# Network with sparse, stick-breaking and differential attention, gated recurrence and feed-forward blocks

A Trainium2 kernel in Tile, and a series of changes to it. Each change is traced through the code, then its result is given.

The body first records every engine operation through `Plan`, which notes the tiles an operation reads and writes and the box of rows and columns it touches. `order` then places the operations and gives each tile one of a fixed number of buffers of its tag (`w4`, `w2`, `w1`, `sm`, `pa` and the weight tags). Weight slabs are streamed in halves by `take` and `fetch`, TensorE multiplies them into `pa` PSUM banks, and ScalarE and VectorE move the results to SBUF, often split into a high and a low part. The attention and recurrence stages are generators in `bg`, which `spin` advances between the projection matmuls. Their order follows from the recorded accesses to shared tiles; for a PSUM tile the recorded box is the whole tile.

## The inputs

The reference program's inputs, by name, type and shape:

~~~text
x: float32 [1, 256, 1024]
c: float32 [1, 1024]
positions: int32 [1, 256]
w_mod: float32 [2, 1024, 6144]
b_mod: float32 [2, 6144]
w_in_even: float32 [1, 1024, 2500]
w_out_even: float32 [1, 1024, 1024]
w_in_odd: float32 [1, 1024, 3072]
lam_q1: float32 [1, 64]
lam_k1: float32 [1, 64]
lam_q2: float32 [1, 64]
lam_k2: float32 [1, 64]
subln_g: float32 [1, 128]
w_out_odd: float32 [1, 1024, 1024]
ln_mix_g: float32 [2, 1024]
ln_mix_b: float32 [2, 1024]
w_gate: float32 [2, 1024, 2816]
w_up: float32 [2, 1024, 2816]
w_down: float32 [2, 2816, 1024]
ln_ffn_g: float32 [2, 1024]
ln_ffn_b: float32 [2, 1024]
meta_tokens_2: float32 [16, 1024]
lb_param_2: float32 [2, 1024]
attn_norm_w_2: float32 [1, 1024]
w_in_2: float32 [1, 1024, 9216]
hgrn_norm_w_2: float32 [1, 128]
conv_w_2: float32 [1, 3, 1024]
w_out_2: float32 [1, 1024, 1024]
ffn_norm_w_2: float32 [1, 1024]
w_up_2: float32 [1, 1024, 5632]
ffn_conv_w_2: float32 [1, 3, 2816]
ffn_conv_b_2: float32 [1, 2816]
w_down_2: float32 [1, 2816, 1024]
final_norm_w_2: float32 [1024]
~~~

## The kernel

This version passes the check below. Parts that the changes do not touch are left out, as marked.

~~~python
import math
from contextlib import ExitStack
import concourse.bass as bass
import concourse.tile as tile
from concourse import mybir
from concourse._compat import with_exitstack
F32 = mybir.dt.float32
F32R = mybir.dt.float32r
I32 = mybir.dt.int32
U8 = mybir.dt.uint8
BF16 = mybir.dt.bfloat16
AF = mybir.ActivationFunctionType
ALU = mybir.AluOpType
AX = mybir.AxisListType
D = 1024
S = 256
KD = 8
NM = 16
NF = 22
FF = 2816
SL = 2048
ALPHA = 4.0 ** 0.25
LN_EPS = 1e-5
EPS = 1e-6
LAM0 = 0.8 - 0.6 * math.exp(-0.3)
NEG = -1.0e30
_V = {}
# ... lines 28 to 33 left out
NV = _n
_C = {}
_n = 0
for _name, _w in (("ident", 128), ("tn", 128), ("neg1", 128), ("inv1024", 128),
                  ("causal", 128), ("strict", 128), ("inv", 1), ("sgn", 1)):
    _C[_name] = _n
    _n += _w
NCST = _n
MOD_ORDER = []
for _l in range(2):
    for _p in (0, 3):
        MOD_ORDER += [(_l, _p + i, k) for k in range(8) for i in range(2)]
        MOD_ORDER += [(_l, _p + 2, k) for k in range(8)]
HOLD = 800.0
LAG = 300
XLAG = 600
BIAS = {'topk': 75, 'dsa': 75, 'sb': 0, 'diff': 0, 'diffo': -275, 'hgrn': 75, 'fetch': 0}
SPIN = [3, 3, 3]
AHEAD = 1
BUFS = {'w4': 19, 'w2': 6, 'w1': 11, 'sm': 16, 'stage': 3, 'mst': 3, 'whi': 6, 'wlo': 6}
NST = 6
W0 = 1
W1 = 2
EACT = 2
WHOLE = 7
ORDER = 0
KORDER = [4, 5, 6, 7, 0, 1, 2, 3] if ORDER == 0 else list(range(8))
SPARE = {'pa': 0, 'w2': 2, 'sm': 6}
class View:
    def __init__(self, name, ap, chain=()):
        self.name, self.sample, self.chain = name, ap, chain
    def _next(self, op, *args, **kw):
        return View(self.name, getattr(self.sample, op)(*args, **kw), self.chain + ((op, args, kw),))
    def __getitem__(self, key):
        return self._next("__getitem__", key)
    def rearrange(self, *args, **kw):
        return self._next("rearrange", *args, **kw)
    def bitcast(self, dt):
        return self._next("bitcast", dt)
    def to_broadcast(self, shape):
        return self._next("to_broadcast", shape)
    @property
    def shape(self):
        return self.sample.shape
    @property
    def dtype(self):
        return self.sample.dtype
    def resolve(self, base):
        for op, args, kw in self.chain:
            base = getattr(base, op)(*args, **kw)
        return base
class Plan:
    HOP = 300.0
    SETS = {AF.Exp: "natural_log_exp_and_others", AF.Ln: "natural_log_exp_and_others", AF.Silu: "silu_and_others",
            AF.Sin: "silu_and_others", AF.Sigmoid: "sigmoid_and_others", AF.Sqrt: "sqrt_and_others"}
    SWITCH = 200
    BACKLOG = 4000.0
    PATIENCE = {'DVE': 150.0, 'ACT': 300.0}
    BLEND = 0.06
    TICK = 10240 / 3
    WARM = 3060.0
    SELF = {"PE": 0.0, "ACT": 150.0, "DVE": 130.0, "POOL": 130.0, "SP": 0.0, "AQ": 0.0, "PQ": 0.0}
    class Engine:
        def __init__(self, plan, name, eng):
            self._p, self._n, self._e = plan, name, eng
        def __getattr__(self, op):
            fn = getattr(self._e, op)
            def call(*args, **kw):
                self._p.record(self._n, op, fn, args, kw)
            return call
# ... lines 104 to 121 left out
    def buffers(self, pool, tag, width, n):
        self.bufs[tag] = [lambda i=i: pool.tile([128, width], F32, name=f"{tag}_{i}", tag=f"{tag}_{i}", bufs=1)
                          for i in range(n)]
        self.form[tag] = self.bufs[tag][0]()
    def tile(self, tag, width, dt=F32, label=""):
        name = f"{label}.{len(self.tiles)}"
        self.tiles[name] = [tag, None, []]
        v = View(name, self.form[tag])
        if mybir.dt.size(dt) != 4:
            v = v.bitcast(dt)
        v = v[:, :width]
        return v if dt == F32 or mybir.dt.size(dt) != 4 else v.bitcast(dt)
    @staticmethod
    def box(ap):
        t = ap.tensor
        row = 1
        for v in t.shape[1:]:
            row *= v
        if ap.space == bass.MemoryType.PSUM:
            return (0, 128, 0, row)
        dims = ap.ap
        p0, f0 = divmod(ap.offset, row)
        f1 = f0 + 1
        for st, n in dims[1:]:
            f1 += st * (n - 1)
        return (p0, p0 + dims[0][1], f0, f1)
    def cost(self, eng, op, writes, reads):
        def size(ap):
            n = 1
            for v in ap.shape[1:]:
                n *= v
            return n
        n = max(size(a) for a in writes + reads)
        if op == "dma_start":
            a = (writes + reads)[0]
            return a.shape[0] * size(a) * 4 / 360.0 + 60.0
        if eng == "PE":
            n = size(writes[0])
            if op == "transpose":
                return 110.0
            if reads[0].dtype == F32:
                return max(214.0, 4 * n / 2.4 + 5) / (2 if reads[0].shape[0] == 64 else 1)
            return (n if n >= 256 or reads[0].dtype == BF16 else 4 * n) / 2.4 + 2.5
        if eng == "ACT":
            ptr = sum(list(a.shape[1:]) == [1] for a in reads[1:])
            src = 53.0 if reads[0].space == bass.MemoryType.PSUM else 94.0
            return src + n * 0.833 + 93.0 * ptr + (90.0 if len(writes) > 1 else 0.0)
        if eng == "POOL":
            return 100.0 + n * 2.2
        sb = all(a.space != bass.MemoryType.PSUM for a in writes + reads)
        if op == "reciprocal":
            return 66.0 + n * 6.5
        fast = sb and op in ("tensor_copy", "tensor_scalar")
        ptr = sum(a.shape[1:] == (1,) or list(a.shape[1:]) == [1] for a in reads[1:]) if "scalar" in op else 0
        return 66.0 + 64.0 * ptr + n * (0.52 if fast else 1.04)
    def record(self, eng, op, fn, args, kw):
        writes, reads = [], []
        for i, a in enumerate(args):
            if isinstance(a, View):
                (writes if i == 0 else reads).append(a)
        for k, a in kw.items():
            if isinstance(a, View):
                (writes if k in ("out", "accum_out") else reads).append(a)
        idx = len(self.ops)
        deps = set()
        mine = []
        for lst, w in ((reads, False), (writes, True)):
            for a in lst:
                name = a.name
                b = self.box(a.sample)
                if self.tiles[name][1] is None:
                    assert w, (op, name)
                    self.tiles[name][1] = idx
                if idx not in self.tiles[name][2][-1:]:
                    self.tiles[name][2].append(idx)
                if name not in mine:
                    mine.append(name)
                h = self.hist.setdefault(name, [])
                keep = []
# ... lines 201 to 222 left out
    def order(self):
# ... lines 224 to 267 left out
        while done < n:
# ... lines 269 to 372 left out
            for e in engs:
                if wait[e]:
                    nxt = min(nxt, max(wait[e][0][0], free[e]))
            assert nxt < float("inf"), "no operation can be placed"
            now = max(nxt, now + 1e-6)
# ... lines 378 to 382 left out
        def real(a):
            if not isinstance(a, View):
                return a
            if a.name not in made:
                made[a.name] = self.bufs[self.tiles[a.name][0]][slot[a.name]]()
            return a.resolve(made[a.name])
# ... lines 389 to 394 left out
def kernel_body(ctx, tc, io, out):
# ... lines 396 to 399 left out
    V, G, A, T = run.vector, run.gpsimd, run.scalar, run.tensor
    cpool = ctx.enter_context(tc.tile_pool(name="consts", bufs=1))
    pool = ctx.enter_context(tc.tile_pool(name="work", bufs=1))
    psum = ctx.enter_context(tc.tile_pool(name="psum", bufs=1, space=bass.MemoryType.PSUM))
    HW = 1024
# ... lines 405 to 413 left out
    def const(name, w, dt=F32):
        run.buffers(cpool, name, w * mybir.dt.size(dt) // 4, 1)
        return run.tile(name, w, dt, name)
    def w4(name, dt=F32):
        return run.tile("w4", 1096, dt, name)
    def w4c(name, w, dt=F32):
        return w4(name, dt)[:, :4 * w].rearrange("p (k n) -> p k n", k=4)
    def w2(name, dt=F32):
        return run.tile("w2", 512, dt, name)
    def w1(name, dt=F32):
        return run.tile("w1", 272, dt, name)
    def sm(name, w):
        return run.tile("sm", w, F32, name)
    def bank(name):
        return run.tile("pa", 512, F32, name)
    def gbank(name):
        return run.tile("pa", 512, F32, name)
    class Vec8:
        def __init__(self, name, w, dt=F32, n=8):
            self.t = [w4c(f"{name}{i}", w, dt) for i in range((n + 3) // 4)]
        def __getitem__(self, k):
            return self.t[k // 4][:, k % 4, :]
    def pair(name, w, n=8):
        return Vec8(name + "h", w, F32R, n), Vec8(name + "l", w, F32R, n)
# ... lines 438 to 443 left out
    def C(name, w=128):
        return cst[:, _C[name]:_C[name] + w]
    def VC(name, j, w=1):
        return vec[:, _V[name] + j:_V[name] + j + w]
# ... lines 448 to 464 left out
    def MV(l, part, k, w=1):
        c = 48 * l + 24 * (part // 3)
        if part % 3 == 2:
            return mod[:, c + 16 + k:c + 16 + k + w]
        c += 2 * k + part % 3
        return mod[:, c:c + 1] if w == 1 else mod[:, c:c + 2 * w - 1:2]
    mod_i = [0]
    def mod_chunks(n, lag=0):
        for _ in range(n):
            i = mod_i[0]
            if i >= 96:
                return
            mod_i[0] += 1
            run.bias += lag
            if 4 <= i < 16 and i % 4 < 2:
                if i % 4 == 0:
                    mod_chunks.st = run.tile("stage", SL, F32, "mst2").rearrange("p (c n) -> p c n", c=2)
                    run.sync.dma_start(mod_chunks.st, io["wmod"][i:i + 2].rearrange("c p n -> p c n"))
                st = mod_chunks.st[:, i % 4, :]
            else:
                st = run.tile("mst", 1024, F32, "mst")
                run.sync.dma_start(st, io["wmod"][i])
            V.scalar_tensor_tensor(st, st, 1.0, scb, op0=ALU.mult, op1=ALU.mult, accum_out=raw[:, i:i + 1])
            run.bias -= lag
            if i < 16 and i % 2:
                cols = slice(i - 1, i + 1)
            elif i >= 16 and i % 24 == 15:
                cols = slice(i - 15, i + 1)
            elif i % 24 == 23:
                cols = slice(i - 7, i + 1)
            else:
                continue
            V.tensor_add(mod[:, cols], raw[:, cols], bm[:, cols])
    def mod_upto(n, lag=0):
        mod_chunks(n - mod_i[0], lag)
    plan = []
    def add_plan(name, n, whole=0):
        for i in range(n):
            plan.append((io[name][i], (HW, HW), i < whole))
    def add_down(name):
        for i in range(12):
            plan.append((io[name][i], (HW, HW) if i % 3 == 0 else (768, HW) if i % 3 == 1 else (HW, 768), False))
# ... lines 507 to 520 left out
    def fetch():
        i = len(halves)
        run.bias += BIAS["fetch"]
        fetch_half(i)
        run.bias -= BIAS["fetch"]
    def fetch_half(i):
        src, ws, whole = plan[i // 2]
        if whole:
            w = run.tile("wlo" if i % 2 else "whi", HW, F32, "whole")
# ... lines 530 to 532 left out
        if i % 2 == 0:
            st = run.tile("stage", SL, F32, "stage")
# ... lines 535 to 538 left out
        hi = run.tile("whi", HW, F32R, "whi")[:, :w]
        lo = run.tile("wlo", HW, F32R, "wlo")[:, :w]
# ... lines 541 to 543 left out
    def take():
        i = used[0]
        used[0] += 1
        while len(halves) < min(i + 1 + AHEAD, 2 * len(plan)):
            fetch()
        return halves[i]
    bg = []
    def spin(n=1):
        for _ in range(n):
            while bg:
                try:
                    run.bias += bg[0][1]
                    next(bg[0][0])
                    run.bias -= bg[0][1]
                    break
                except StopIteration:
                    run.bias -= bg[0][1]
                    bg.pop(0)
    def drain():
        while bg:
            spin()
    ALLK = list(range(8))
    def mm3(ps, w, j, X, k, tok, start, stop):
# ... lines 567 to 573 left out
        T.matmul(ps, lo[:, sl], X[0][k][:, tok], start=False, stop=stop, skip_group_check=True)
    def group(X, toks, ks=ALLK, outer=False):
        n = len(toks)
        ws = [take() for _ in range(n)]
        pss = [gbank("ps_g")[:, :t.stop - t.start] for t in toks]
        idx = [(c, k) for k in range(8) for c in range(n)] if outer else [(c, k) for c in range(n) for k in range(8)]
        for c, k in idx:
            mm3(pss[c], ws[c], ks[k], X, ks[k], toks[c], k == 0, k == 7)
        return pss
    def gemm_pair(X):
        ps = gbank("ps_g")
        for c in range(2):
            w = take()
            for k in range(8):
                mm3(ps[:, c * S:(c + 1) * S], w, k, X, k, slice(0, S), k == 0, k == 7)
        return ps
# ... lines 590 to 597 left out
    def split(Xh, Xl, src):
        A.activation(Xh, src, AF.Copy)
        V.tensor_sub(Xl, src, Xh.bitcast(F32))
    def scale_split(Xh, Xl, src, g):
        A.activation(Xh, src, AF.Identity, scale=g)
        V.scalar_tensor_tensor(Xl, src, g, Xh.bitcast(F32), op0=ALU.mult, op1=ALU.subtract)
    def two(ap):
        return ap.rearrange("p (a b) -> p a b", a=2)
    def scores(o, c, left, right, stop=False):
        for a in range(2):
            r = slice(a * 64, a * 64 + 64)
            T.matmul(o[a][:, c, :], left[r], right[r], start=c == 0, stop=stop, skip_group_check=True)
    def root(dst, eps, src=None):
        V.tensor_scalar(dst, dst if src is None else src, 0.0, eps, op0=ALU.max, op1=ALU.add)
        A.activation(dst, dst, AF.Sqrt)
        V.reciprocal(dst, dst)
    class Norm:
        def __init__(self, xa, g1, lv, d=None, sq=None, cut=7):
            self.xa, self.g1, self.lv, self.sq, self.cut = xa, g1, lv, sq, cut
            self.d = d or Vec8("d", S)
# ... lines 618 to 623 left out
        def add(self, k, y):
# ... lines 625 to 654 left out
            if k == 7:
# ... lines 656 to 666 left out
                if self.sq:
                    self.root_sq(p[:, 4:10], st)
        def column(self, c, a, first=False, last=False):
            for t in range(2):
                T.matmul(self.p[:, 2 * c + t:2 * c + t + 1], a[:, t * 128:t * 128 + 128], one1024,
                         start=first and t == 0, stop=last, skip_group_check=True)
        def spread(self, dst, col):
            run.hold = HOLD
            for t in range(2):
                T.transpose(dst[:, t * 128:t * 128 + 128], col[:, t:t + 1].to_broadcast([128, 128]), ident)
            run.hold = 0.0
# ... lines 678 to 714 left out
        def keep(self):
            A.activation(self.rm[:, :S], self.r, AF.Copy)
            A.activation(self.rm[:, S:], self.mr, AF.Copy)
        def normal(self, k):
            V.tensor_mul(self.d[k], self.d[k], self.r)
            V.tensor_sub(self.d[k], self.d[k], self.mr)
        def scaled(self, k, g, ng, off):
            w = w1("lnw")[:, :S]
            A.activation(w, self.mr, AF.Identity, scale=ng, bias=off)
            V.scalar_tensor_tensor(self.d[k], self.d[k], g, self.r, op0=ALU.mult, op1=ALU.mult)
            V.tensor_add(self.d[k], self.d[k], w)
        def fix(self, dst, ps):
            gw = sm("gw", 2)
            A.activation(gw, ps[:, S:S + 2], AF.Copy)
            w = w1("lnw")[:, :S]
            A.activation(w, self.rm[:, S:], AF.Identity, scale=gw[:, 0:1], bias=gw[:, 1:2])
            V.tensor_mul(dst, ps[:, :S], self.rm[:, :S])
            V.tensor_add(dst, dst, w)
# ... lines 733 to 747 left out
    def ln_next(norm, t, X):
        for k in range(8):
            h = w1("lnh")[:, :S]
            norm.normal(k)
            A.activation(h, norm.d[k], AF.Identity, scale=t[:, 16 + k:17 + k], bias=t[:, 2 * k + 1:2 * k + 2])
            split(X[0][k], X[1][k], h)
        norm.keep()
        xa = norm.d
        run.bias += XLAG
        for k in range(8):
            A.activation(xa[k], xa[k], AF.Identity, scale=t[:, 24 + k:25 + k], bias=t[:, 32 + k:33 + k])
        run.bias -= XLAG
        return xa
    ALLT = slice(0, S)
    UT = slice(0, S + 2)
# ... lines 763 to 784 left out
    def rope_parts(ps, n):
        rot = w2("rot")[:, :n * S].rearrange("p (a b) -> p a b", a=n)
        t1 = w2("rt1")[:, :n * S].rearrange("p (a b) -> p a b", a=n)
        for q in range(4):
            s = q ^ 1
            A.activation(rot[q * 32:q * 32 + 32], ps[s * 32:s * 32 + 32], AF.Copy)
        V.tensor_mul(t1, ps, cosT[:, None, :].to_broadcast([128, n, S]))
        V.tensor_mul(rot, rot, sinT[:, None, :].to_broadcast([128, n, S]))
        return t1, rot
    Xf = Vec8("x", S)
    X = (*(pair("x", S) if WHOLE < 10 else (None, None)), Xf)
# ... lines 796 to 844 left out
    def rope_out(ps, dst):
        t1, t2 = rope_parts(two(ps), 2)
        V.tensor_add(two(dst), t1, t2)
# ... lines 848 to 887 left out
    rest = pss[2:]
    def next_pair():
        return rest.pop(0) if rest else gemm_pair(X)
    qd = [w4("qd0"), w4("qd1")]
    def do_qd():
        for i in range(2):
            rope_out(next_pair(), qd[i][:, :512])
            mod_chunks(2, LAG)
            spin(SPIN[0])
    O = pair("o", S)
    def softmax_pair(e, o, nk):
        ms = sm("ms", 2)
        ls = sm("ls", 2)
        V.tensor_reduce(ms, o, axis=AX.X, op=ALU.max)
        V.tensor_scalar(ms, ms, -0.125, None, op0=ALU.mult)
        for a in range(2):
            A.activation(e[:, a, :nk], o[:, a, :], AF.Exp, scale=0.125, bias=ms[:, a:a + 1], accum_out=ls[:, a:a + 1])
        V.reciprocal(ls, ls)
        return ls
    def gen_dsa():
        for t in range(2):
            nk = 128 * (t + 1)
            PT = [w4c(f"pt{t}{i}", S) for i in range(t + 1)]
            for i in range(2):
                o = [two(bank("ps_i")[:, :2 * nk]) for _ in range(2)]
                for c in range(2):
                    scores(o, c, qd[i][:, c * S + t * 128:c * S + t * 128 + 128], kz_d[:, :nk])
                es = []
                for a in range(2):
                    T.matmul(o[a], identb, biasb[:, t, None, :nk].to_broadcast([128, 2, nk]), start=False, stop=True,
                             skip_group_check=True)
                    e = two(w2("e"))
                    ls = softmax_pair(e, o[a], nk)
                    for c in range(2):
                        A.activation(e[:, c, :nk], e[:, c, :nk], AF.Copy, scale=ls[:, c:c + 1])
                    es.append(e)
                for c in range(2):
                    for st in range(t + 1):
                        pt = bank("ps_t")
                        for a in range(2):
                            T.transpose(pt[:, a * 128:a * 128 + 128], es[a][:, c, st * 128:st * 128 + 128], ident)
                        A.activation(PT[st].rearrange("p j (a q) -> p a j q", a=2)[:, :, 2 * i + c, :], two(pt[:, :256]), AF.Copy)
                    yield
            ps = bank("ps_o")
            for st in range(t + 1):
                for a in range(2):
                    T.matmul(ps[a * 64:a * 64 + 64, :].rearrange("p (j q) -> p j q", j=4), vtok[:, st, 0:64],
                             PT[st][:, :, a * 128:a * 128 + 128], start=st == 0, stop=st == t, skip_group_check=True)
            tk = slice(t * 128, t * 128 + 128)
            o = ps.rearrange("p (j q) -> p j q", j=4)
            A.activation(O[0].t[1][:, :, tk], o, AF.Copy)
            V.tensor_sub(O[1].t[1][:, :, tk], o, O[0].t[1][:, :, tk].bitcast(F32))
            yield
    qs, ks = w4c("qsb", S), w4c("ksb", S)
    def do_sb():
        for i in range(2):
            ps = next_pair()
            A.activation(qs[:, 2 * i:2 * i + 2, :], two(ps), AF.Copy, scale=0.125)
            mod_chunks(2, LAG)
            spin(SPIN[0])
        for i in range(2):
            ps = next_pair()
            A.activation(ks[:, 2 * i:2 * i + 2, :], two(ps), AF.Copy)
            mod_chunks(2, LAG)
            spin(SPIN[0])
    vsb = w4("vsb")[:, :1024].rearrange("p (t n) -> p t n", t=2)
    def gemm_tok(X, dst):
        pss = [gbank("ps_v") for _ in range(2)]
        for q in range(4):
            hi, lo = take()
            for t in range(2):
                tk = slice(t * 128, t * 128 + 128)
                for j in range(2):
                    k = q * 2 + j
                    ws = slice(j * 512, j * 512 + 512)
                    if lo is None:
                        T.matmul(pss[t], X[2][k][:, tk], hi[:, ws], start=k == 0, stop=k == 7)
                        continue
                    T.matmul(pss[t], X[0][k][:, tk], hi[:, ws], start=k == 0, stop=False)
                    T.matmul(pss[t], X[1][k][:, tk], hi[:, ws], start=False, stop=False)
                    T.matmul(pss[t], X[0][k][:, tk], lo[:, ws], start=False, stop=k == 7)
            spin(SPIN[1])
        for t in range(2):
            A.activation(dst[:, t, :], pss[t], AF.Copy)
    def gen_sb():
        for j in range(4):
            z = [bank("ps_z") for _ in range(2)]
            for a in range(2):
                r = slice(a * 64, a * 64 + 64)
                T.matmul(z[a][:, 0:256], ks[r, j, 0:128], qs[r, j, :], start=True, stop=False, skip_group_check=True)
            for a in range(2):
                r = slice(a * 64, a * 64 + 64)
                T.matmul(z[a][:, 256:384], ks[r, j, 128:256], qs[r, j, 128:256], start=False, stop=False, skip_group_check=True)
            sp = two(w4("sp")[:, :768])
            for a in range(2):
                T.matmul(z[a][:, 0:512].rearrange("p (b n) -> p b n", b=2)[:, :, 0:128], identb,
                         strib[:, None, :].to_broadcast([128, 2, 128]), start=False, stop=True, skip_group_check=True)
                A.activation(sp[:, a, :], z[a][:, :384], AF.Abs)
            A.activation(sp, sp, AF.Exp, scale=-1.0)
            A.activation(sp, sp, AF.Ln, bias=1.0)
            for a in range(2):
                V.scalar_tensor_tensor(sp[:, a, :], z[a][:, :384], 0.0, sp[:, a, :], op0=ALU.max, op1=ALU.add)
            yield
            w = w4("wsb")
            for a in range(2):
                T.matmul(z[a][:, :384], C("tn"), sp[:, a, :], start=False, stop=False, skip_group_check=True)
                T.matmul(z[a][:, 128:256], C("neg1"), sp[:, a, 256:384], start=False, stop=True, skip_group_check=True)
                A.activation(w[:, a * 384:a * 384 + 384], z[a][:, :384], AF.Exp)
            yield
            ps = bank("ps_o")
            for a in range(2):
                h = 2 * j + a
                T.matmul(ps[a * 64:a * 64 + 64, 0:256], vsb[:, 0, h * 64:h * 64 + 64], w[:, a * 384:a * 384 + 256],
                         start=True, stop=False, skip_group_check=True)
            for a in range(2):
                h = 2 * j + a
                T.matmul(ps[a * 64:a * 64 + 64, 128:256], vsb[:, 1, h * 64:h * 64 + 64],
                         w[:, a * 384 + 256:a * 384 + 384], start=False, stop=True, skip_group_check=True)
            split(O[0][j], O[1][j], ps[:, :256])
            yield
    def do_v():
        gemm_tok(X, vsb)
    if ORDER == 0:
        do_qd()
        bg.append((gen_dsa(), BIAS["dsa"]))
        do_sb()
        do_v()
        bg.append((gen_sb(), BIAS["sb"]))
    elif ORDER == 1:
        do_sb()
        do_v()
        bg.append((gen_sb(), BIAS["sb"]))
        do_qd()
        bg.append((gen_dsa(), BIAS["dsa"]))
    else:
        do_sb()
        do_qd()
        do_v()
        bg.append((gen_sb(), BIAS["sb"]))
        bg.append((gen_dsa(), BIAS["dsa"]))
    while bg:
        spin(3)
        if mod_i[0] < 40:
            mod_chunks(2, LAG)
    mod_upto(40, LAG)
    def out_proj(O, norm, korder):
        pss = group(O, [ALLT] * 4, korder, outer=True)
        for c in range(4):
            norm.add(c, pss[c])
        for c in range(4, 8):
            norm.add(c, group(O, [ALLT], korder)[0])
    lv = ln_vectors(0, "lmg", "lmb", MV(0, 4, 0, 8), MV(0, 3, 0, 8))
    norm = Norm(xa, MV(0, 2, 0, 8), lv)
    out_proj(O, norm, KORDER)
    def ffn_act(Gp, j, gate, up, bias=None):
        sg = w1("sg")[:, :S]
        A.activation(sg, gate, AF.Silu)
        V.tensor_mul(sg, sg, up)
        split(Gp[0][j], Gp[1][j], sg)
    def ffn(norm, lv, mods):
        Gp = pair("g", S, NF)
        pss = group(norm.U, [UT] * 4, outer=True)
        X = pair("x", S)
        xa = ln_next(norm, lv, X)
        for j in range(2):
            f = w2("ff")
            norm.fix(f[:, :S], pss[2 * j])
            norm.fix(f[:, S:], pss[2 * j + 1])
# ... lines 1056 to 1066 left out
        return Gp, xa
    Gp, xa = ffn(norm, lv, 72)
    lv = ln_vectors(0, "lfg", "lfb", MV(1, 1, 0, 8), MV(1, 0, 0, 8))
    norm = Norm(xa, MV(0, 5, 0, 8), lv)
    gemm_down(Gp, norm.add)
    lam = const("lam", 8)
    V.tensor_mul(lam[:, 0:2], VC("lam", 0, 2), VC("lam", 2, 2))
    ps = bank("ps_s")
    T.matmul(ps[:, 0:2], C("inv1024"), lam[:, 0:2], start=True, stop=True)
    A.activation(lam[:, 2:4], ps[:, 0:2], AF.Exp, scale=1024.0)
    V.tensor_sub(lam[:, 4:5], lam[:, 2:3], lam[:, 3:4])
    V.tensor_scalar(lam[:, 5:6], lam[:, 4:5], LAM0, -1.0, op0=ALU.add, op1=ALU.mult)
    nlam = lam[:, 5:6]
    V.tensor_scalar(lam[:, 6:7], VC("slg", 0), 1.0 - LAM0, None, op0=ALU.mult)
    slg = lam[:, 6:7]
    aT = [None] * 8
    def gen_diff(h, qk):
        for t in range(2):
            nk = 128 * (t + 1)
            o = [two(bank("ps_i")[:, :2 * nk]) for _ in range(2)]
            for c in range(2):
                scores(o, c, qk[c][:, 0, t * 128:t * 128 + 128], qk[c][:, 1, :nk])
            es = []
            for a in range(2):
                T.matmul(o[a][:, :, t * 128:nk], identb, causb[:, None, :].to_broadcast([128, 2, 128]), start=False,
                         stop=True, skip_group_check=True)
                e = two(w2("e"))
                es.append((e, softmax_pair(e, o[a], nk)))
            (e0, l0), (e1, l1) = es
            for c in range(2):
                V.tensor_scalar(e1[:, c, :nk], e1[:, c, :nk], l1[:, c:c + 1], nlam, op0=ALU.mult, op1=ALU.mult)
                V.scalar_tensor_tensor(e0[:, c, :nk], e0[:, c, :nk], l0[:, c:c + 1], e1[:, c, :nk], op0=ALU.mult, op1=ALU.add)
            yield
            for c in range(2):
                pt = bank("ps_t")
                for st in range(t + 1):
                    T.transpose(pt[:, st * 128:st * 128 + 128], e0[:, c, st * 128:st * 128 + 128], ident)
                if t == 0:
                    A.activation(aT[h + c][:, 0:128], pt[:, 0:128], AF.Copy)
                else:
                    A.activation(aT[h + c][:, 128:384], pt[:, 0:256], AF.Copy)
                yield
    pss = group(norm.U, [UT] * 4, outer=True)
    X = pair("x", S)
    xa = ln_next(norm, lv, X)
    aTt, kzt = None, None
    for h in range(8):
        if h < 2:
            ps = w2("qkf")
            norm.fix(ps[:, :S], pss[2 * h])
            norm.fix(ps[:, S:], pss[2 * h + 1])
        elif h < 4:
            if h == 2:
                pss = group(X, [ALLT] * 4, outer=True)
            ps = None
        else:
            ps = gemm_pair(X)
        if h % 2 == 0:
            aTt, kzt = w4("aT"), w4("qk")
        aT[h] = aTt[:, (h % 2) * 384:(h % 2) * 384 + 384]
        qk = two(kzt[:, (h % 2) * 512:(h % 2) * 512 + 512])
        if ps is not None:
            t1, t2 = rope_parts(two(ps), 2)
            V.tensor_add(qk, t1, t2)
        else:
            for c in range(2):
                t1, t2 = rope_parts(pss[2 * (h - 2) + c][:, None, :], 1)
                V.tensor_add(qk[:, c, :], t1[:, 0, :], t2[:, 0, :])
        if h % 2 == 0:
            qk0 = qk
        else:
            bg.append((gen_diff(h - 1, (qk0, qk)), BIAS["diff"]))
        if h >= 2:
            spin(SPIN[0])
    O = pair("o", S)
    def gen_diff_out(h, v, c):
        vs = slice(c * 128, c * 128 + 128)
        ps = bank("ps_o")
        for t in range(2):
            for st in range(t + 1):
                T.matmul(ps[:, t * 128:t * 128 + 128], aT[h][:, (t + st) * 128:(t + st) * 128 + 128], v[:, st, vs],
                         start=st == 0, stop=st == t, skip_group_check=True)
        ss = sm("ss", 2)
        o = w2("oo")
        for t in range(2):
            A.activation(o[:, t * 128:t * 128 + 128], ps[:, t * 128:t * 128 + 128], AF.Square, accum_out=ss[:, t:t + 1])
        V.tensor_scalar(ss, ss, 1.0 / 128, None, op0=ALU.mult)
        root(ss, LN_EPS)
        for t in range(2):
            V.tensor_scalar(o[:, 256 + t * 128:384 + t * 128], ps[:, t * 128:t * 128 + 128], ss[:, t:t + 1], None, op0=ALU.mult)
        yield
        pt = bank("ps_t")
        for t in range(2):
            T.transpose(pt[:, t * 128:t * 128 + 128], o[:, 256 + t * 128:384 + t * 128], ident)
        scale_split(O[0][h], O[1][h], pt[:, :S], slg)
        yield
    for half in range(2):
        v = w4("vt")[:, :1024].rearrange("p (t n) -> p t n", t=2)
        gemm_tok(X, v)
        for c in range(4):
            bg.append((gen_diff_out(half * 4 + c, v, c), BIAS["diffo"]))
    drain()
    mod_upto(88, LAG)
    lv = ln_vectors(1, "lmg", "lmb", MV(1, 4, 0, 8), MV(1, 3, 0, 8))
    norm = Norm(xa, MV(1, 2, 0, 8), lv)
    out_proj(O, norm, ALLK)
    Gp, xa = ffn(norm, lv, 96)
    L = S + NM
    R0 = NM - 2
    NR = S + 2
# ... lines 1177 to 1207 left out
    H = Vec8("hh", L)
# ... lines 1209 to 1214 left out
    class Rms:
        def __init__(self, n, w=None, cut=7):
            self.n, self.i, self.w, self.cut = n, 0, w, cut
            self.tiles = [(0, 128), (128, 128)] + ([(n - 32, 32)] if n > S else [])
            self.U = pair("u", n) if w is not None else None
        def add(self, h):
# ... lines 1221 to 1240 left out
            if i == 7:
# ... lines 1242 to 1259 left out
                if self.U:
                    self.r = self.rs
        def column(self, a, first=False, last=False):
            for t, (t0, w) in enumerate(self.tiles):
                T.matmul(self.p[:w, t:t + 1], a[:, t0:t0 + w], one1024, start=first and t == 0, stop=last,
                         skip_group_check=True)
# ... lines 1266 to 1279 left out
    def rms_next(rms, hs, w, X):
        for k in range(8):
            u = w1("u")[:, :rms.n]
            V.scalar_tensor_tensor(u, hs[k], w[:, k:k + 1], rms.r, op0=ALU.mult, op1=ALU.mult)
            split(X[0][k], X[1][k], u)
    M = None
    GA, MB = [None] * 8, [None] * 8
    def gen_hgrn(half, kt, km, q, P, lfm, vt, vm, qm):
# ... lines 1288 to 1296 left out
        su = su[:, 0:16]
        A.activation(su, su, AF.Exp)
        kd = w1("kd")[:, :256].rearrange("p (h c s) -> p h c s", h=4, c=2)
        V.memset(kd, 0.0)
        for c in range(2):
            V.tensor_mul(kd[:, :, c, 0:16], su[:, :, c, :].rearrange("p s h -> p h s"), km)
        yield
        pk = bank("ps_h")
        for h in range(4):
            T.transpose(pk[0:32, h * 128:h * 128 + 128], kd[:, h, 0, :], ident)
        kdt = w2("kdt")
        A.activation(kdt[0:32, :], pk[0:32, :], AF.Copy)
        pa = bank("ps_h")
        for h in range(4):
            for c in range(2):
                T.matmul(pa[0:32, h * 2 + c:h * 2 + c + 1], kd[:, h, 1 - c, :], qm[:, h, c:c + 1], start=True, stop=True,
                         skip_group_check=True)
        am = w1("am")[:, :128].rearrange("p (h n) -> p h n", h=4)
        V.memset(am[0:32], 0.0)
        V.tensor_copy(am[0:32, :, 0:2], pa[0:32, 0:8].rearrange("p (h n) -> p h n", h=4))
        yield
        p0 = bank("ps_h")
        for h in range(4):
            T.matmul(p0[:, h * 128:h * 128 + 128], kdt[0:32, h * 128:h * 128 + 128], vm[0:32, h * 128:h * 128 + 128],
                     start=True, stop=True, skip_group_check=True)
        aux = w4("aux")
        S0 = aux[:, 0:512]
        A.activation(S0, p0, AF.Copy)
        yield
        At = w4c("at", S)
        Ac = aux[:, 512:1024].rearrange("p (h n) -> p h n", h=4)
        Sx = w4c("sx", S)
        V.memset(Sx, 0.0)
        def tiles(t):
            return t.rearrange("p a b -> p (a b)").rearrange("p (q n) -> p q n", n=128)
        def quads(t, hp):
            return t[:, 2 * hp:2 * hp + 2, :].rearrange("p a b -> p (a b)").rearrange("p (a b) -> p a b", b=128)
        for hp in range(2):
            ps = bank("ps_h")
            for a in range(2):
                for t in range(2):
                    tk = slice(t * 128, t * 128 + 128)
                    T.matmul(ps[:, (a * 2 + t) * 128:(a * 2 + t) * 128 + 128], kt[:, 2 * hp + a, tk], q[:, 2 * hp + a, tk],
                             start=True, stop=True, skip_group_check=True)
            V.tensor_mul(quads(At, hp), ps.rearrange("p (a b) -> p a b", b=128), ident[:, None, :].to_broadcast([128, 4, 128]))
            yield
        for lv in range(8):
            B = 1 << lv
            def blk(t):
                return t.rearrange("p h n -> p (h n)").rearrange("p (a c b) -> p a c b", c=2, b=B)
            Pb, Sb, Kb, Qb = blk(P), blk(Sx), blk(kt), blk(q)
            Xt = w4c("xt", S)
            Xb = blk(Xt)
            nb = 1024 // (2 * B)
            A.activation(Xb[:, :, 0, :], Sb[:, :, 0, :], AF.Exp)
            A.activation(Xb[:, :, 1, :], Pb[:, :, 1, :], AF.Exp)
            V.tensor_mul(Xb[:, :, 0, :], Xb[:, :, 0, :], Kb[:, :, 0, :])
            V.tensor_mul(Xb[:, :, 1, :], Xb[:, :, 1, :], Qb[:, :, 1, :])
            if lv < 7:
                V.tensor_add(Sb[:, :, 0, :], Sb[:, :, 0, :], Pb[:, :, 1, B - 1:B].to_broadcast([128, nb, B]))
            V.tensor_add(Pb[:, :, 1, :], Pb[:, :, 1, :], Pb[:, :, 0, B - 1:B].to_broadcast([128, nb, B]))
            yield
            if lv < 7:
                n = 128 - B
                ps = bank("ps_h")[0:n, :].rearrange("p (q i b) -> p q i b", q=8, b=B)
                for h in range(4):
                    for t in range(2):
                        xs = Xt[:, h, t * 128:t * 128 + 128]
                        T.matmul(ps[:, 2 * h + t], xs[:, 0:n], xs.rearrange("p (i c b) -> p c i b", c=2, b=B)[:, 1],
                                 start=True, stop=True, skip_group_check=True)
                V.copy_predicated(tiles(At)[0:n].rearrange("p q (i c b) -> p q c i b", c=2, b=B)[:, :, 1],
                                  msk[0:n, None, lv * 128:lv * 128 + 128].to_broadcast([n, 8, 128]).rearrange(
                                      "p q (i c b) -> p q c i b", c=2, b=B)[:, :, 1], ps)
                yield
            else:
                ps = bank("ps_h")
                for h in range(4):
                    T.matmul(ps[:, h * 128:h * 128 + 128], Xt[:, h, 0:128], Xt[:, h, 128:256], start=True, stop=True,
                             skip_group_check=True)
                A.activation(Ac.rearrange("p h n -> p (h n)"), ps, AF.Copy)
                yield
        A.activation(P, P, AF.Exp)
        V.tensor_mul(P, P, q)
        yield
        for h in range(4):
            j = half * 4 + h
            ps = bank("ps_o")
            hv = slice(h * 128, h * 128 + 128)
            o3 = ps[:, 0:384].rearrange("p (t n) -> p t n", t=3)
            T.matmul(ps[0:32, 256:384], am[0:32, h, :], vm[0:32, hv], start=True, stop=True, skip_group_check=True)
            for t in range(2):
                tk = slice(t * 128, t * 128 + 128)
                T.matmul(ps[:, tk], P[:, h, tk], S0[:, hv], start=True, stop=False, skip_group_check=True)
                if t:
                    T.matmul(ps[:, tk], Ac[:, h, :], vt[:, 0, hv], start=False, stop=False, skip_group_check=True)
                T.matmul(ps[:, tk], At[:, h, tk], vt[:, t, hv], start=False, stop=True, skip_group_check=True)
            ss = sm("ss", 3)
            V.memset(ss[:, 2:3], 1.0)
            o = w2("oo")
            for t, w in ((0, 128), (1, 128), (2, 32)):
                A.activation(o[:w, t * 128:t * 128 + 128], o3[:w, t, :], AF.Square, accum_out=ss[:w, t:t + 1])
            V.tensor_scalar(ss, ss, 1.0 / 128, None, op0=ALU.mult)
            root(ss, EPS)
            for t, w in ((0, 128), (1, 128), (2, 32)):
                V.tensor_scalar(o[:w, t * 128:t * 128 + 128], o3[:w, t, :], ss[:w, t:t + 1], None, op0=ALU.mult)
            yield
            pt = bank("ps_t")
            T.transpose(pt[:, 0:32], o[0:32, 256:384], ident[0:32, 0:32])
            for t in range(2):
                T.transpose(pt[:, 2 + t * 128:130 + t * 128], o[:, t * 128:t * 128 + 128], ident)
            while GA[j] is None:
                yield
            y = w1("ya")[:, :NR]
            V.scalar_tensor_tensor(y, pt[:, :NR], VC("hnw", 0), GA[j], op0=ALU.mult, op1=ALU.mult)
# ... lines 1411 to 1414 left out
    X = None
    for half in range(2):
        kt = w4c("kt", S)
        fs = w4c("fs", L)
        if half == 0:
            pss = group(norm.U, [slice(0, S + 2 + NM)] * 4, outer=True)
            X = pair("x", L)
# ... lines 1422 to 1456 left out
        P = w4c("pp", S)
# ... lines 1458 to 1472 left out
        if M is None:
            M = pair("m", NR)
# ... lines 1475 to 1522 left out
    X = pair("x", NR)
# ... lines 1524 to 1538 left out
    def fin(k, ps):
        h = H[k][:, NM:]
        V.tensor_add(h, h, ps)
        rms.add(h)
        A.activation(hn[k], h, AF.Copy, scale=VC("finw", k))
# ... lines 1544 to 1556 left out
    def chunks(a):
        return np.ascontiguousarray(a.T.reshape(8, 128, -1).transpose(1, 0, 2))
# ... lines 1559 to 1562 left out
    def put(name, a, off=0):
        a = a.reshape(-1, 128).T
        vecs[:, _V[name] + off:_V[name] + off + a.shape[1]] = a
# ... lines 1566 to 1601 left out
    def slabs(cols):
        n = cols.shape[1] // 256
        return np.ascontiguousarray(
            cols.reshape(8, 128, n, 2, 128).transpose(2, 1, 3, 0, 4).reshape(n, 128, SL))
    def tok_slabs(cols):
        n = cols.shape[1] // 512
        return np.ascontiguousarray(
            cols.reshape(2, 4, 128, n, 512).transpose(3, 0, 2, 1, 4).reshape(2 * n, 128, SL))
# ... lines 1610 to 1617 left out
    def inter(*ws):
        return np.concatenate([w.reshape(1024, -1, 1, 128) for w in ws], axis=2).reshape(1024, -1)
# ... lines 1620 to 1647 left out
def kernel(**inputs):
# ... lines 1649 to 1656 left out
    for name, a in arrays.items():
        feed[f"in_{name}_dram"] = a
        io[name] = nc.dram_tensor(f"in_{name}_dram", a.shape, _mybir.dt.from_np(a.dtype), kind="ExternalInput").ap()
    out = nc.dram_tensor("out_0_dram", (1024, 256), F32, kind="ExternalOutput").ap()
# ... lines 1661 to 1665 left out
~~~

## The check

Each version is built for the chip and then run in the instruction-level simulator with its race detector on. The run must end, and the outputs must be finite and agree with the reference within bounds. A version can fail by a data race (a PSUM bank conflict among them), a semaphore race, a deadlock, NaN or inf, wrong values, a read of memory that it has not written, or a refusal by the build. The simulator fills memory that was never written with NaN and refuses most reads of bytes that still belong to an earlier tile. Tile gives a tile its slot at its first write; tiles of one tag take their slots in the order in which the code first writes them, while other ready work may be reordered; a deadlock over slots is found when the kernel is built.

## Change 1, to the kernel above

~~~diff
--- before.py
+++ after.py
@@ -999,8 +999,6 @@
                 h = 2 * j + a
                 T.matmul(ps[a * 64:a * 64 + 64, 0:256], vsb[:, 0, h * 64:h * 64 + 64], w[:, a * 384:a * 384 + 256],
                          start=True, stop=False, skip_group_check=True)
-            for a in range(2):
-                h = 2 * j + a
                 T.matmul(ps[a * 64:a * 64 + 64, 128:256], vsb[:, 1, h * 64:h * 64 + 64],
                          w[:, a * 384 + 256:a * 384 + 384], start=False, stop=True, skip_group_check=True)
             split(O[0][j], O[1][j], ps[:, :256])
~~~

In `gen_sb`, the two `a` loops over the `ps_o` matmuls become one, so each half of `ps` gets its start and its stop matmul back to back. Two things are to be checked: whether the `start=True` matmul for `a=1` leaves the finished sums in `ps[0:64]` intact, and whether each `start=False` matmul into columns 128:256 adds to its own half's first product.

`ps` is one 2 KiB `pa` bank. For `a=0` both matmuls write partitions 0 to 63, which are quadrants 0 and 1; for `a=1` both write 64 to 127, quadrants 2 and 3. The PSUM page of the Trainium skill states that a starting matmul clears written-bits of its bank only in the 32-partition quadrants it writes, and never clears data. The `a=1` start therefore touches neither bits nor sums of `ps[0:64]`.

Within one `a`, the `start=True` matmul writes columns 0:256 and sets their bits. The `start=False` matmul then writes columns 128:256 on the same 64 partitions. `box` returns `(0, 128, 0, row)` for PSUM, so the two accesses conflict, and TensorE completes matmuls in program order. The bits of all 128 columns are set, so the second product is added to the first.

The columns of `w` that are read lie in `a * 384` to `a * 384 + 384`, the range that the `AF.Exp` for this `a` wrote. `split` is recorded after all four matmuls and reads finished sums in both halves.

Verdict: it passes the check.

Result: the version passed the check.

## Change 2, on top of change 1

This one passes the check and is taken as given; later changes start from it.

~~~diff
--- before.py
+++ after.py
@@ -1325,8 +1325,6 @@
         Ac = aux[:, 512:1024].rearrange("p (h n) -> p h n", h=4)
         Sx = w4c("sx", S)
         V.memset(Sx, 0.0)
-        def tiles(t):
-            return t.rearrange("p a b -> p (a b)").rearrange("p (q n) -> p q n", n=128)
         def quads(t, hp):
             return t[:, 2 * hp:2 * hp + 2, :].rearrange("p a b -> p (a b)").rearrange("p (a b) -> p a b", b=128)
         for hp in range(2):
@@ -1355,17 +1353,16 @@
             V.tensor_add(Pb[:, :, 1, :], Pb[:, :, 1, :], Pb[:, :, 0, B - 1:B].to_broadcast([128, nb, B]))
             yield
             if lv < 7:
-                n = 128 - B
-                ps = bank("ps_h")[0:n, :].rearrange("p (q i b) -> p q i b", q=8, b=B)
-                for h in range(4):
-                    for t in range(2):
-                        xs = Xt[:, h, t * 128:t * 128 + 128]
-                        T.matmul(ps[:, 2 * h + t], xs[:, 0:n], xs.rearrange("p (i c b) -> p c i b", c=2, b=B)[:, 1],
-                                 start=True, stop=True, skip_group_check=True)
-                V.copy_predicated(tiles(At)[0:n].rearrange("p q (i c b) -> p q c i b", c=2, b=B)[:, :, 1],
-                                  msk[0:n, None, lv * 128:lv * 128 + 128].to_broadcast([n, 8, 128]).rearrange(
-                                      "p q (i c b) -> p q c i b", c=2, b=B)[:, :, 1], ps)
-                yield
+                for hp in range(2):
+                    ps = bank("ps_h")
+                    for a in range(2):
+                        for t in range(2):
+                            xs = Xt[:, 2 * hp + a, t * 128:t * 128 + 128]
+                            T.matmul(ps[:, (a * 2 + t) * 128:(a * 2 + t) * 128 + 128], xs, xs, start=True, stop=True,
+                                     skip_group_check=True)
+                    V.copy_predicated(quads(At, hp), msk[:, None, lv * 128:lv * 128 + 128].to_broadcast([128, 4, 128]),
+                                      ps.rearrange("p (a b) -> p a b", b=128))
+                    yield
             else:
                 ps = bank("ps_h")
                 for h in range(4):
~~~

## Change 3, on top of change 2

~~~diff
--- before.py
+++ after.py
@@ -929,8 +929,8 @@
                         A.activation(PT[st].rearrange("p j (a q) -> p a j q", a=2)[:, :, 2 * i + c, :], two(pt[:, :256]), AF.Copy)
                     yield
             ps = bank("ps_o")
-            for st in range(t + 1):
-                for a in range(2):
+            for a in range(2):
+                for st in range(t + 1):
                     T.matmul(ps[a * 64:a * 64 + 64, :].rearrange("p (j q) -> p j q", j=4), vtok[:, st, 0:64],
                              PT[st][:, :, a * 128:a * 128 + 128], start=st == 0, stop=st == t, skip_group_check=True)
             tk = slice(t * 128, t * 128 + 128)
~~~

In `gen_dsa`, the loops around the `ps_o` matmuls are swapped, so all `st` steps of one half of `ps` are issued before the other half starts. Two things are to be checked: whether the `start=True` matmul for `a=1` leaves the complete sums in `ps[0:64]` intact, and whether each half still opens with `st=0` and accumulates the `st=1` product onto it.

Each matmul writes `ps[a * 64:a * 64 + 64, :]`: 4 × 128 = 512 fp32 columns, one whole 2 KiB bank, on 64 partitions. `a=0` covers quadrants 0 and 1, `a=1` quadrants 2 and 3. By the PSUM page of the Trainium skill, a start clears the written-bits of the whole bank, but only in the 32-partition quadrants the matmul writes, and the clearing leaves data alone. The `a=1` start falls on quadrants 2 and 3, so the complete sums in `ps[0:64]` keep their values.

The flags still depend on `st` alone: `start=st == 0, stop=st == t`. For `t=0` each half receives one matmul that both starts and stops. For `t=1` the order is `a=0` with `st` 0 and 1, then `a=1` with `st` 0 and 1. In each half `st=0` overwrites and sets the bits of all 512 columns, and `st=1` finds them set and adds.

Every `PT[st]` tile was filled in the preceding `i` loop. The `A.activation` and `V.tensor_sub` that read `o` are recorded after every matmul.

Verdict: it passes the check.

Result: the version passed the check.

## Change 4, on top of change 2

~~~diff
--- before.py
+++ after.py
@@ -929,8 +929,8 @@
                         A.activation(PT[st].rearrange("p j (a q) -> p a j q", a=2)[:, :, 2 * i + c, :], two(pt[:, :256]), AF.Copy)
                     yield
             ps = bank("ps_o")
-            for st in range(t + 1):
-                for a in range(2):
+            for a in range(2):
+                for st in range(t + 1):
                     T.matmul(ps[a * 64:a * 64 + 64, :].rearrange("p (j q) -> p j q", j=4), vtok[:, st, 0:64],
                              PT[st][:, :, a * 128:a * 128 + 128], start=st == 0, stop=st == t, skip_group_check=True)
             tk = slice(t * 128, t * 128 + 128)
@@ -997,10 +997,10 @@
             ps = bank("ps_o")
             for a in range(2):
                 h = 2 * j + a
-                T.matmul(ps[a * 64:a * 64 + 64, 0:256], vsb[:, 0, h * 64:h * 64 + 64], w[:, a * 384:a * 384 + 256],
+                T.matmul(ps[a * 64:a * 64 + 64, 0:256], vsb[:, 0, h * 64:h * 64 + 64], w[:, a * 256:a * 256 + 256],
                          start=True, stop=False, skip_group_check=True)
                 T.matmul(ps[a * 64:a * 64 + 64, 128:256], vsb[:, 1, h * 64:h * 64 + 64],
-                         w[:, a * 384 + 256:a * 384 + 384], start=False, stop=True, skip_group_check=True)
+                         w[:, 512 + a * 128:512 + a * 128 + 128], start=False, stop=True, skip_group_check=True)
             split(O[0][j], O[1][j], ps[:, :256])
             yield
     def do_v():
~~~

`gen_dsa` swaps the loops around its `ps_o` matmuls, and the `ps_o` matmuls of `gen_sb` read `w` at new column offsets. Two things are to be checked: whether the `start=True` matmul for `a=1` in `gen_dsa` leaves `ps[0:64]` intact, and whether the columns of `w` read for each `a` are those its `AF.Exp` activation wrote for that head and key block.

In `gen_dsa`, `a=0` writes partitions 0 to 63 and `a=1` writes 64 to 127. The Trainium skill's PSUM page confines the bits cleared by a start to the quadrants written, and here those are 2 and 3. The sums in `ps[0:64]` survive the swapped loops.

In `gen_sb` the writer is `A.activation(w[:, a * 384:a * 384 + 384], z[a][:, :384], AF.Exp)`. Within each 384 columns, 0:256 hold key block 0 for queries 0 to 255 and 256:384 hold key block 1 for queries 128 to 255. So head `a=0` owns `w` 0:384 and `a=1` owns 384:768.

The readers now use `a * 256` and `512 + a * 128`. For `a=0`, key block 1 reads 512:640, which is head 1, key block 0, queries 128 to 255. For `a=1`, key block 0 reads 256:512: its first 128 columns are head 0's key block 1, the rest are head 1's queries 0 to 127 in place of 128 to 255. All these columns are written, so the values are finite, but `vsb` is multiplied by weights of other heads, blocks and queries, and `split` carries wrong sums into `O`.

Verdict: it gives wrong values.

Result: the version gave wrong values.

~~~text
output 0 (1, 256, 1024): relative error 3.145e-01 (under 2e-2 is asked for); farthest at (0, 200, 426): -7.930116176605225 for 34.85463333129883
~~~

## Change 5, on top of change 2

~~~diff
--- before.py
+++ after.py
@@ -929,8 +929,8 @@
                         A.activation(PT[st].rearrange("p j (a q) -> p a j q", a=2)[:, :, 2 * i + c, :], two(pt[:, :256]), AF.Copy)
                     yield
             ps = bank("ps_o")
-            for st in range(t + 1):
-                for a in range(2):
+            for a in range(2):
+                for st in range(t + 1):
                     T.matmul(ps[a * 64:a * 64 + 64, :].rearrange("p (j q) -> p j q", j=4), vtok[:, st, 0:64],
                              PT[st][:, :, a * 128:a * 128 + 128], start=st == 0, stop=st == t, skip_group_check=True)
             tk = slice(t * 128, t * 128 + 128)
@@ -1078,32 +1078,27 @@
     V.tensor_scalar(lam[:, 6:7], VC("slg", 0), 1.0 - LAM0, None, op0=ALU.mult)
     slg = lam[:, 6:7]
     aT = [None] * 8
-    def gen_diff(h, qk):
+    def gen_diff(h, q, kz):
         for t in range(2):
             nk = 128 * (t + 1)
-            o = [two(bank("ps_i")[:, :2 * nk]) for _ in range(2)]
-            for c in range(2):
-                scores(o, c, qk[c][:, 0, t * 128:t * 128 + 128], qk[c][:, 1, :nk])
-            es = []
-            for a in range(2):
-                T.matmul(o[a][:, :, t * 128:nk], identb, causb[:, None, :].to_broadcast([128, 2, 128]), start=False,
-                         stop=True, skip_group_check=True)
-                e = two(w2("e"))
-                es.append((e, softmax_pair(e, o[a], nk)))
-            (e0, l0), (e1, l1) = es
-            for c in range(2):
-                V.tensor_scalar(e1[:, c, :nk], e1[:, c, :nk], l1[:, c:c + 1], nlam, op0=ALU.mult, op1=ALU.mult)
-                V.scalar_tensor_tensor(e0[:, c, :nk], e0[:, c, :nk], l0[:, c:c + 1], e1[:, c, :nk], op0=ALU.mult, op1=ALU.add)
+            ps = bank("ps_i")
+            o = two(ps[:, :2 * nk])
+            T.matmul(o, q[:, t * 128:t * 128 + 128], two(kz)[:, :, :nk], start=True, stop=False, skip_group_check=True)
+            T.matmul(o[:, :, t * 128:nk], identb, causb[:, None, :].to_broadcast([128, 2, 128]), start=False, stop=True,
+                     skip_group_check=True)
+            e = two(w2("e"))
+            ls = softmax_pair(e, o, nk)
+            V.tensor_scalar(e[:, 1, :nk], e[:, 1, :nk], ls[:, 1:2], nlam, op0=ALU.mult, op1=ALU.mult)
+            V.scalar_tensor_tensor(e[:, 0, :nk], e[:, 0, :nk], ls[:, 0:1], e[:, 1, :nk], op0=ALU.mult, op1=ALU.add)
             yield
-            for c in range(2):
-                pt = bank("ps_t")
-                for st in range(t + 1):
-                    T.transpose(pt[:, st * 128:st * 128 + 128], e0[:, c, st * 128:st * 128 + 128], ident)
-                if t == 0:
-                    A.activation(aT[h + c][:, 0:128], pt[:, 0:128], AF.Copy)
-                else:
-                    A.activation(aT[h + c][:, 128:384], pt[:, 0:256], AF.Copy)
-                yield
+            pt = bank("ps_t")
+            for st in range(t + 1):
+                T.transpose(pt[:, st * 128:st * 128 + 128], e[:, 0, st * 128:st * 128 + 128], ident)
+            if t == 0:
+                A.activation(aT[h][:, 0:128], pt[:, 0:128], AF.Copy)
+            else:
+                A.activation(aT[h][:, 128:384], pt[:, 0:256], AF.Copy)
+            yield
     pss = group(norm.U, [UT] * 4, outer=True)
     X = pair("x", S)
     xa = ln_next(norm, lv, X)
@@ -1119,21 +1114,25 @@
             ps = None
         else:
             ps = gemm_pair(X)
+        q = w1("qh")[:, :S]
         if h % 2 == 0:
-            aTt, kzt = w4("aT"), w4("qk")
+            aTt, kzt = w4("aT"), w4("kz")
+            G.memset(kzt[:, 0:1024], 0.0)
         aT[h] = aTt[:, (h % 2) * 384:(h % 2) * 384 + 384]
-        qk = two(kzt[:, (h % 2) * 512:(h % 2) * 512 + 512])
+        kz = kzt[:, (h % 2) * 512:(h % 2) * 512 + 512]
         if ps is not None:
             t1, t2 = rope_parts(two(ps), 2)
-            V.tensor_add(qk, t1, t2)
+            parts = [(t1[:, c, :], t2[:, c, :]) for c in range(2)]
         else:
+            parts = []
             for c in range(2):
                 t1, t2 = rope_parts(pss[2 * (h - 2) + c][:, None, :], 1)
-                V.tensor_add(qk[:, c, :], t1[:, 0, :], t2[:, 0, :])
-        if h % 2 == 0:
-            qk0 = qk
-        else:
-            bg.append((gen_diff(h - 1, (qk0, qk)), BIAS["diff"]))
+                parts.append((t1[:, 0, :], t2[:, 0, :]))
+        V.tensor_add(q, parts[0][0], parts[0][1])
+        for a in range(2):
+            V.tensor_add(kz[a * 64:a * 64 + 64, a * S:a * S + S], parts[1][0][a * 64:a * 64 + 64],
+                         parts[1][1][a * 64:a * 64 + 64])
+        bg.append((gen_diff(h, q, kz), BIAS["diff"]))
         if h >= 2:
             spin(SPIN[0])
     O = pair("o", S)
~~~

`gen_diff` now handles one head with a full-height matmul against a zero-padded `kz`, queries move to `w1` tiles, and `gen_dsa` swaps its `ps_o` loops. Two things are to be checked: whether each half of `kz` outside the two `tensor_add` writes is zero when read, and whether `w1` and `w2` have slots for the waiting `q` tiles and both `rope_parts` results.

`G.memset(kzt[:, 0:1024], 0.0)` runs at even `h` and covers both heads' 512 columns. Each head then writes only rows `a * 64:a * 64 + 64` of columns `a * S:a * S + S`, within its own 512. The memset, the adds and the matmul on `two(kz)` are recorded in that order on one tile with overlapping boxes. In map `a` the other 64 rows stay zero, so the full-height product sums only that map's rows, as `scores` did by slicing.

Slots, in recorded order: a `q` is last read at the third of its generator's four steps, and `spin(SPIN[0])` advances three steps per `h` from 2. At most four `q` tiles wait at once, against 11 `w1` buffers. At `h` 2 and 3, `parts` holds two `rope_parts` results, four `w2` tiles; at `h=3` one `e` of the first generator is also alive, making five of six. Later `h` need two plus at most one. At most three `kz` tiles wait at once, one more than the `qk` tiles before; with at most four `aT`, four of `X` and two of `xa` that makes no more than 13 of 19 `w4` buffers in this loop. First writes of `w4` and `w1` tiles follow code order, so the earliest unplaced operation finds a buffer of these two tags, and with five of six in use at most, `w2` likely has enough too.

The swapped `gen_dsa` halves lie in separate quadrants, and a start clears bits only in those written.

Verdict: it passes the check.

Result: the version passed the check.

## Change 6, on top of change 2

~~~diff
--- before.py
+++ after.py
@@ -929,8 +929,8 @@
                         A.activation(PT[st].rearrange("p j (a q) -> p a j q", a=2)[:, :, 2 * i + c, :], two(pt[:, :256]), AF.Copy)
                     yield
             ps = bank("ps_o")
-            for st in range(t + 1):
-                for a in range(2):
+            for a in range(2):
+                for st in range(t + 1):
                     T.matmul(ps[a * 64:a * 64 + 64, :].rearrange("p (j q) -> p j q", j=4), vtok[:, st, 0:64],
                              PT[st][:, :, a * 128:a * 128 + 128], start=st == 0, stop=st == t, skip_group_check=True)
             tk = slice(t * 128, t * 128 + 128)
@@ -938,11 +938,17 @@
             A.activation(O[0].t[1][:, :, tk], o, AF.Copy)
             V.tensor_sub(O[1].t[1][:, :, tk], o, O[0].t[1][:, :, tk].bitcast(F32))
             yield
-    qs, ks = w4c("qsb", S), w4c("ksb", S)
+    qz = [w4("qz0"), w4("qz1")]
+    ks = w4c("ksb", S)
+    for i in range(2):
+        G.memset(qz[i], 0.0)
     def do_sb():
         for i in range(2):
-            ps = next_pair()
-            A.activation(qs[:, 2 * i:2 * i + 2, :], two(ps), AF.Copy, scale=0.125)
+            ps = two(next_pair())
+            for c in range(2):
+                for a in range(2):
+                    A.activation(qz[i][a * 64:a * 64 + 64, c * 512 + a * S:c * 512 + a * S + S], ps[a * 64:a * 64 + 64, c, :],
+                                 AF.Copy, scale=0.125)
             mod_chunks(2, LAG)
             spin(SPIN[0])
         for i in range(2):
@@ -971,28 +977,27 @@
             A.activation(dst[:, t, :], pss[t], AF.Copy)
     def gen_sb():
         for j in range(4):
-            z = [bank("ps_z") for _ in range(2)]
-            for a in range(2):
-                r = slice(a * 64, a * 64 + 64)
-                T.matmul(z[a][:, 0:256], ks[r, j, 0:128], qs[r, j, :], start=True, stop=False, skip_group_check=True)
-            for a in range(2):
-                r = slice(a * 64, a * 64 + 64)
-                T.matmul(z[a][:, 256:384], ks[r, j, 128:256], qs[r, j, 128:256], start=False, stop=False, skip_group_check=True)
-            sp = two(w4("sp")[:, :768])
-            for a in range(2):
-                T.matmul(z[a][:, 0:512].rearrange("p (b n) -> p b n", b=2)[:, :, 0:128], identb,
-                         strib[:, None, :].to_broadcast([128, 2, 128]), start=False, stop=True, skip_group_check=True)
-                A.activation(sp[:, a, :], z[a][:, :384], AF.Abs)
-            A.activation(sp, sp, AF.Exp, scale=-1.0)
-            A.activation(sp, sp, AF.Ln, bias=1.0)
-            for a in range(2):
-                V.scalar_tensor_tensor(sp[:, a, :], z[a][:, :384], 0.0, sp[:, a, :], op0=ALU.max, op1=ALU.add)
+            qzj = two(qz[j // 2][:, (j % 2) * 512:(j % 2) * 512 + 512])
+            za, zb = bank("ps_z"), bank("ps_z")
+            T.matmul(two(za), ks[:, j, 0:128], qzj, start=True, stop=False, skip_group_check=True)
+            T.matmul(two(zb[:, :256]), ks[:, j, 128:256], qzj[:, :, 128:256], start=True, stop=False, skip_group_check=True)
+            for ap in (two(za)[:, :, 0:128], two(zb[:, :256])):
+                T.matmul(ap, identb, strib[:, None, :].to_broadcast([128, 2, 128]), start=False, stop=True,
+                         skip_group_check=True)
+            sp = w4("sp")
+            A.activation(sp[:, 0:512], za, AF.Abs)
+            A.activation(sp[:, 512:768], zb[:, :256], AF.Abs)
+            A.activation(sp[:, :768], sp[:, :768], AF.Exp, scale=-1.0)
+            A.activation(sp[:, :768], sp[:, :768], AF.Ln, bias=1.0)
+            V.scalar_tensor_tensor(sp[:, 0:512], za, 0.0, sp[:, 0:512], op0=ALU.max, op1=ALU.add)
+            V.scalar_tensor_tensor(sp[:, 512:768], zb[:, :256], 0.0, sp[:, 512:768], op0=ALU.max, op1=ALU.add)
             yield
+            T.matmul(za, C("tn"), sp[:, 0:512], start=False, stop=False, skip_group_check=True)
+            T.matmul(two(za)[:, :, 128:256], C("neg1"), two(sp[:, 512:768]), start=False, stop=True, skip_group_check=True)
+            T.matmul(zb[:, :256], C("tn"), sp[:, 512:768], start=False, stop=True, skip_group_check=True)
             w = w4("wsb")
-            for a in range(2):
-                T.matmul(z[a][:, :384], C("tn"), sp[:, a, :], start=False, stop=False, skip_group_check=True)
-                T.matmul(z[a][:, 128:256], C("neg1"), sp[:, a, 256:384], start=False, stop=True, skip_group_check=True)
-                A.activation(w[:, a * 384:a * 384 + 384], z[a][:, :384], AF.Exp)
+            A.activation(w[:, 0:512], za, AF.Exp)
+            A.activation(w[:, 512:768], zb[:, :256], AF.Exp)
             yield
             ps = bank("ps_o")
             for a in range(2):
~~~

`gen_sb` now takes both heads' scores from zero-padded `qz` tiles, with `za`, `zb`, `sp` and `w` laid out by key block, and `gen_dsa` swaps its `ps_o` loops. Two things are to be checked: whether the `qz` rows belonging to the other head are zero at each score matmul, and whether the `ps_o` matmuls read `w` at the columns written for their head and key block.

`G.memset(qz[i], 0.0)` is recorded before `do_sb` is called and clears the whole tile. The activations then write rows `a * 64:a * 64 + 64` at columns `c * 512 + a * S` only, 256 wide. `qzj` takes the 512 columns with `c = j % 2`, so for each `a` the other head's 64 rows are still zero and each score contains one head.

The writers of `w` are now `A.activation(w[:, 0:512], za, AF.Exp)` and `A.activation(w[:, 512:768], zb[:, :256], AF.Exp)`. Key block 0 lies at 0:256 for head 0 and 256:512 for head 1; key block 1 lies at 512:640 and 640:768.

The `ps_o` matmuls keep `a * 384` offsets. For `a=0`, key block 1 reads 256:384, which is head 1, key block 0, queries 0 to 127. For `a=1`, key block 0 reads 384:640: first head 1's queries 128 to 255 in place of 0 to 127, then head 0's key block 1. Only 0:256 and 640:768 match their readers. Every column is written and finite, so nothing stops the run, and `split` stores wrong attention sums in `O`.

Verdict: it gives wrong values.

Result: the version gave wrong values.

~~~text
output 0 (1, 256, 1024): relative error 3.911e-01 (under 2e-2 is asked for); farthest at (0, 119, 83): -16.746906280517578 for 28.905004501342773
~~~
